# A change to a kernel

A Trainium2 kernel in Tile. Each change is traced through the code before it is run; then its result is given, and at the end why.

## The inputs

From the reference program:

~~~python
D_MODEL = 1024
BATCH = 1
SEQ = 256
DEPTH = 2
D_CONV = D_MODEL
CONV_GROUPS = 8
SHORT_CONV_K = 3
D_RNN = D_MODEL
RNN_HEADS = 4
RNN_HEAD_DIM = D_RNN // RNN_HEADS
RNN_CONV_K = 4
LRU_C = 8.0
N_BRANCH = 2
D_FF = 2816
D_IN = 3 * D_CONV + 2 * D_RNN + N_BRANCH * D_MODEL
SPLITS = (D_CONV, 2 * D_CONV, 3 * D_CONV, 3 * D_CONV + D_RNN, 3 * D_CONV + 2 * D_RNN)
ALPHA = (2.0 * DEPTH) ** 0.25
BETA = (8.0 * DEPTH) ** -0.25
LN_EPS = 1e-5
kernel_name = "hybrid_shortconv_rglru_macaron_deepnorm"
_drawn_inputs = setup_inputs
def setup_inputs(seed: int = 0) -> dict:
    key = jax.random.key(seed)
    ks = jax.random.split(key, 20)
    f32 = jnp.float32
    nrm = lambda k, shape, scale: jax.random.normal(k, shape, f32) * scale
    x = jax.random.normal(ks[0], (BATCH, SEQ, D_MODEL), f32)
    w_in = nrm(ks[1], (DEPTH, D_MODEL, D_IN), D_MODEL ** -0.5)
    b_merge = nrm(ks[2], (DEPTH, N_BRANCH * D_MODEL), 0.1)
    sc_w = nrm(ks[3], (DEPTH, SHORT_CONV_K, D_CONV), SHORT_CONV_K ** -0.5)
    rc_w = nrm(ks[4], (DEPTH, RNN_CONV_K, D_RNN), RNN_CONV_K ** -0.5)
    rc_b = nrm(ks[5], (DEPTH, D_RNN), 0.02)
    rg_w = nrm(ks[6], (DEPTH, 2, RNN_HEADS, RNN_HEAD_DIM, RNN_HEAD_DIM), RNN_HEAD_DIM ** -0.5)
    rg_b = nrm(ks[7], (DEPTH, 2, D_RNN), 0.1)
    u = jax.random.uniform(ks[8], (DEPTH, D_RNN), f32, 0.9, 0.999)
    s_a = u ** (1.0 / LRU_C)
    a_param = jnp.log(s_a) - jnp.log1p(-s_a)
    w_out_conv = nrm(ks[9], (DEPTH, D_CONV, D_MODEL), D_CONV ** -0.5)
    w_out_rnn = nrm(ks[10], (DEPTH, D_RNN, D_MODEL), D_RNN ** -0.5)
    w_o = nrm(ks[11], (DEPTH, D_MODEL, D_MODEL), BETA * D_MODEL ** -0.5)
    ffn_w1 = nrm(ks[12], (DEPTH, 2, D_MODEL, 2 * D_FF), D_MODEL ** -0.5)
    ffn_w2 = nrm(ks[13], (DEPTH, 2, D_FF, D_MODEL), BETA * D_FF ** -0.5)
    ln_g = 1.0 + nrm(ks[14], (DEPTH, 3, D_MODEL), 0.02)
    ln_b = nrm(ks[15], (DEPTH, 3, D_MODEL), 0.02)
    return {"x": x, "w_in": w_in, "b_merge": b_merge, "sc_w": sc_w, "rc_w": rc_w,
            "rc_b": rc_b, "rg_w": rg_w, "rg_b": rg_b, "a_param": a_param,
            "w_out_conv": w_out_conv, "w_out_rnn": w_out_rnn, "w_o": w_o,
            "ffn_w1": ffn_w1, "ffn_w2": ffn_w2, "ln_g": ln_g, "ln_b": ln_b}
def setup_inputs(seed=0):
    import zlib
    import numpy as np
    out = dict(_drawn_inputs(seed))
    spreads = {}
    factors = {'b_merge': 5.035, 'rc_b': 3.927, 'rg_b': 8.0}
    for name, (base, spread) in spreads.items():
        noise = np.random.default_rng([zlib.crc32(name.encode()), seed]).standard_normal(out[name].shape)
        drawn = base * np.exp(spread * noise) if base else spread * noise
        out[name] = __import__('jax').numpy.asarray(drawn.astype(out[name].dtype))
    for name, factor in factors.items():
        out[name] = (out[name] * factor).astype(out[name].dtype)
    return out
~~~

## The kernel

This version passes the check below.

~~~python
import math
from contextlib import ExitStack, nullcontext
import concourse.bass as bass
import concourse.tile as tile
from concourse import mybir
from concourse.masks import make_identity
from concourse._compat import with_exitstack
F32 = mybir.dt.float32
F32R = mybir.dt.float32r
AF = mybir.ActivationFunctionType
ALU = mybir.AluOpType
P = 128
NBUF = 6
NRAW = 4
NSLOT = 14
LAG = 3
LOOK = 6
WARM = 8
NFILL = 2
AHEAD = 400
MIX = [
    (t.rstrip("0123"), int(t[-1]) if t[-1].isdigit() else 0)
    for t in (
        "c0 x0 v0 x1 x2 x3 rg0 c1 rg1 b0 v1 rg2 b1 rg3 sqrt c2 v2 b2 c3 v3 b3 lru0 gb0 lru1 "
        "wc0 wc1 wc2 lru2 wc3 ga0 ga1 lru3 ga2 ga3 y0 y1 y2 y3 gb1 gb2 gb3 wr0 wr1 wr2 wr3"
    ).split()
]
class Unit:
    def __init__(self, srcs, shape):
        self.srcs, self.shape = srcs, shape
@with_exitstack
def trunk_kernel(
    ctx: ExitStack,
    tc: tile.TileContext,
    x: bass.AP,
    w_in: bass.AP,
    b_merge: bass.AP,
    sc_w: bass.AP,
    rc_w: bass.AP,
    rc_b: bass.AP,
    rg_w: bass.AP,
    rg_b: bass.AP,
    a_param: bass.AP,
    w_out_conv: bass.AP,
    w_out_rnn: bass.AP,
    w_o: bass.AP,
    ffn_w1: bass.AP,
    ffn_w2: bass.AP,
    ln_g: bass.AP,
    ln_b: bass.AP,
    out: bass.AP,
):
    nc = tc.nc
    _, S, D = x.shape
    DEPTH = w_in.shape[0]
    DFF = ffn_w2.shape[2]
    NT = S // P
    KD = D // P
    KF = DFF // P
    NPF = KF // 2
    ALPHA = (2.0 * DEPTH) ** 0.25
    EPS = 1e-5
    GC = math.sqrt(2.0 / math.pi)
    NPAIR = KD // 2
    const = ctx.enter_context(tc.tile_pool(name="const", bufs=1))
    praw = ctx.enter_context(tc.tile_pool(name="praw", bufs=NRAW))
    phi = ctx.enter_context(tc.tile_pool(name="phi", bufs=NBUF))
    plo = ctx.enter_context(tc.tile_pool(name="plo", bufs=NBUF))
    act = ctx.enter_context(tc.tile_pool(name="act", bufs=NSLOT))
    small = ctx.enter_context(tc.tile_pool(name="small", bufs=4))
    pw = ctx.enter_context(tc.tile_pool(name="pw", bufs=8, space=bass.MemoryType.PSUM))
    def slot(name, dt=F32):
        return act.tile([P, 2, S], dt, tag="s", name=name)
    def bank(name):
        return pw.tile([P, 512], F32, tag="w", name=name)
    def f(ap):
        return ap.bitcast(F32)
    ident = const.tile([P, P], F32, name="ident")
    xtok = const.tile([P, NT, D], F32, name="xtok")
    xh = const.tile([P, KD, S], F32R, name="xh")
    xl = const.tile([P, KD, S], F32R, name="xl")
    yh = const.tile([P, KD * S + 128], F32R, name="yh")
    yl = const.tile([P, KD * S + 128], F32R, name="yl")
    gB = const.tile([P, D], F32, name="gB")
    bB = const.tile([P, D], F32, name="bB")
    NV = 13 * KD
    O_BM, O_SC, O_RC, O_RB, O_RG, O_A = 0, 2 * KD, 5 * KD, 9 * KD, 10 * KD, 12 * KD
    vec = const.tile([P, DEPTH, NV], F32, name="vec")
    hbm = const.tile([P, DEPTH, 2 * KD], F32, name="hbm")
    hrg = const.tile([P, DEPTH, 2 * KD], F32, name="hrg")
    sp2 = const.tile([P, DEPTH, KD], F32, name="sp2")
    tiny = const.tile([P, 1], F32, name="tiny")
    mhalf = const.tile([P, 1], F32, name="mhalf")
    def load_x(hh):
        for t in range(NT):
            cols = slice(hh * 512, (hh + 1) * 512)
            nc.sync.dma_start(out=xtok[:, t, cols], in_=x[0, t * P : (t + 1) * P, cols])
    rows = []
    def load_vectors():
        r = slot("rows")[:NV, :, :P]
        for src, o, n in (
            (b_merge, O_BM, 2 * KD),
            (sc_w.rearrange("l k d -> l (k d)"), O_SC, 3 * KD),
            (rc_w.rearrange("l k d -> l (k d)"), O_RC, 4 * KD),
            (rc_b, O_RB, KD),
            (rg_b.rearrange("l k d -> l (k d)"), O_RG, 2 * KD),
            (a_param, O_A, KD),
        ):
            nc.sync.dma_start(out=r[o : o + n], in_=src.rearrange("l (r p) -> r l p", p=P))
        rows.extend(r[:, l, :] for l in range(DEPTH))
    def vectors_pe():
        ps = bank("vps")
        for l in range(DEPTH):
            nc.tensor.transpose(ps[:, l * NV : (l + 1) * NV], rows[l], ident[:NV, :NV])
        nc.scalar.copy(vec.rearrange("p l v -> p (l v)"), ps[:, : DEPTH * NV])
    def vectors_post():
        nc.vector.tensor_scalar_mul(hbm, vec[:, :, O_BM : O_BM + 2 * KD], 0.5)
        nc.vector.tensor_scalar_mul(hrg, vec[:, :, O_RG : O_RG + 2 * KD], 0.5)
        a = vec[:, :, O_A : O_A + KD]
        shp = [P, DEPTH, KD]
        t = {n: const.tile(shp, F32, name=f"sp_{n}") for n in ("na", "e", "base", "d", "q", "acc")}
        nc.vector.scalar_tensor_tensor(t["na"], a, -1.0, a, op0=ALU.mult, op1=ALU.min)
        nc.gpsimd.memset(t["base"], math.e)
        nc.gpsimd.tensor_tensor(t["e"], t["base"], t["na"], op=ALU.pow)
        nc.vector.tensor_scalar_add(t["d"], t["e"], 2.0)
        nc.vector.reciprocal(t["d"], t["d"])
        nc.vector.tensor_mul(t["d"], t["d"], t["e"])
        nc.vector.tensor_mul(t["q"], t["d"], t["d"])
        nc.vector.tensor_scalar_mul(t["acc"], t["q"], 1.0 / 19)
        for n in (17, 15, 13, 11, 9, 7, 5, 3):
            nc.vector.scalar_tensor_tensor(
                t["acc"], t["acc"], 1.0 / n, t["q"], op0=ALU.add, op1=ALU.mult
            )
        nc.vector.scalar_tensor_tensor(t["acc"], t["acc"], 1.0, t["d"], op0=ALU.add, op1=ALU.mult)
        nc.vector.tensor_scalar(t["na"], a, -1.0, 0.0, op0=ALU.mult, op1=ALU.max)
        nc.vector.scalar_tensor_tensor(
            t["na"], t["acc"], 2.0, t["na"], op0=ALU.mult, op1=ALU.add
        )
        nc.vector.tensor_scalar_mul(sp2, t["na"], 2.0)
    units = []
    last_mm = [None]
    gate = [None, 0]
    def unit(srcs, shape):
        units.append(Unit(srcs, shape))
        return units[-1]
    def unit_a(w, c0):
        return unit([(0, w[:, c0 : c0 + 256].rearrange("(k p) c -> p k c", p=P))], (KD, 256))
    def unit_b(w, q):
        return unit([(0, w[q * 256 : (q + 1) * 256, :].rearrange("(k p) c -> p k c", p=P))], (2, D))
    def unit_half(parts, h):
        n = 512 // len(parts)
        srcs = []
        for i, (w, c0) in enumerate(parts):
            s = w[h * 512 : (h + 1) * 512, c0 : c0 + n].rearrange("(k p) c -> p k c", p=P)
            srcs.append((i * n, s))
        return unit(srcs, (4, 512))
    def load_unit(u, parts=1):
        u.raw = praw.tile([P, 2048], F32, tag="raw", name="raw")
        u.hi = phi.tile([P, 2048], F32R, tag="hi", name="hi")
        u.lo = plo.tile([P, 2048], F32R, tag="lo", name="lo")
        view = lambda t: t.rearrange("p (a b) -> p a b", b=u.shape[-1])
        u.h, u.l = view(u.hi), view(u.lo)
        n = u.shape[0] // parts
        for i in range(parts):
            ks = slice(i * n, (i + 1) * n)
            for c0, src in u.srcs:
                u.load = nc.sync.dma_start(out=view(u.raw)[:, ks, c0 : c0 + src.shape[-1]], in_=src[:, ks])
    def high(u, i=0, parts=1, copy=None):
        part = slice(i * 2048 // parts, (i + 1) * 2048 // parts)
        (copy or nc.scalar.copy)(u.hi[:, part], u.raw[:, part])
    def low(u, i=0, parts=1):
        part = slice(i * 2048 // parts, (i + 1) * 2048 // parts)
        with tc.issue_after(gate[0]) if gate[1] else nullcontext():
            nc.vector.tensor_sub(u.lo[:, part], u.raw[:, part], f(u.hi[:, part]))
        gate[1] = max(gate[1] - 1, 0)
    def emit_unit(u):
        load_unit(u)
        high(u)
        low(u)
    def mm(ps, lhs, rhs, first, last):
        last_mm[0] = nc.tensor.matmul(ps, lhs, rhs, start=first, stop=last).ins
        return last_mm[0]
    def mm_cols(ps, u, c, xs, first=True, last=True):
        for k, ah, al in xs:
            mm(ps, u.h[:, k, c : c + P], ah, first and k == xs[0][0], False)
        for k, ah, al in xs:
            mm(ps, u.h[:, k, c : c + P], al, False, False)
        for k, ah, al in xs:
            mm(ps, u.l[:, k, c : c + P], ah, False, last and k == xs[-1][0])
    def row(t, k, n, shift=0):
        return t[:, shift + k * S : shift + (k + n) * S]
    def split(name, v, j=NPAIR, shift=0):
        if j < NPAIR:
            h, lo = (row(t, 2 * j, 2, shift).rearrange("p (a b) -> p a b", b=S) for t in (yh, yl))
        else:
            h, lo = slot(name + "h", F32R), slot(name + "l", F32R)
        nc.scalar.copy(h, v)
        nc.vector.tensor_sub(lo, v, f(h))
        return h, lo
    steps = []
    def step(pe=None, post=None, free=0, need=()):
        steps.append((pe, post, free, need))
    def x_pairs():
        return [(k, xh[:, k, :], xl[:, k, :]) for k in range(KD)]
    def warm_up(n):
        ps = bank("warm")
        for i in range(n):
            nc.tensor.matmul(ps, warm[:, :P], warm, start=True, stop=True)
    def turn(t, hh):
        ps = bank("xT")
        for i in range(4):
            c = 4 * hh + i
            nc.tensor.transpose(ps[:, i * P : (i + 1) * P], xtok[:, t, c * P : (c + 1) * P], ident)
        v = ps.rearrange("p (k s) -> p k s", s=P)
        dh = xh[:, 4 * hh : 4 * hh + 4, t * P : (t + 1) * P]
        dl = xl[:, 4 * hh : 4 * hh + 4, t * P : (t + 1) * P]
        nc.scalar.copy(dh, v)
        return dl, v, dh
    def rest(dl, v, dh):
        return nc.vector.tensor_sub(dl, v, f(dh))
    def transpose_x(t, hh):
        return rest(*turn(t, hh))
    def load_gb(l, n, behind):
        with tc.issue_after(behind.load.ins):
            nc.sync.dma_start(out=gB, in_=ln_g[l, n : n + 1, :].broadcast_to([P, D]))
            nc.sync.dma_start(out=bB, in_=ln_b[l, n : n + 1, :].broadcast_to([P, D]))
    def layer_norm(t, acc, c, last):
        st = small.tile([P, len(acc), 6], F32, tag="st", name="st")
        mv = small.tile([P, 2], F32, tag="mv", name="mv")
        rs = small.tile([P, 1], F32, tag="rs", name="rs")
        z = xtok[:, t, :]
        for i, (c0, n, ps) in enumerate(acc):
            zc = z[:, c0 : c0 + n]
            nc.vector.scalar_tensor_tensor(zc, ps, c, zc, op0=ALU.mult, op1=ALU.add)
            nc.vector.bn_stats(st[:, i, :], zc)
        nc.vector.bn_aggr(mv, st)
        nc.vector.tensor_scalar_add(rs, mv[:, 1:2], EPS)
        nc.gpsimd.tensor_tensor(rs, rs, mhalf, op=ALU.pow)
        for hh in range(2):
            s_ = slice(hh * 512, (hh + 1) * 512)
            nc.vector.scalar_tensor_tensor(z[:, s_], z[:, s_], mv[:, 0:1], gB[:, s_], op0=ALU.subtract, op1=ALU.mult)
            nc.vector.scalar_tensor_tensor(z[:, s_], z[:, s_], rs, bB[:, s_], op0=ALU.mult, op1=ALU.add)
            if last:
                nc.sync.dma_start(out=out[0, t * P : (t + 1) * P, s_], in_=z[:, s_])
            elif t == 0:
                transpose_x(t, hh)
    def form_b(us, stat, c, l, n, last):
        Q = len(us)
        cuts = [[(0, 512), (512, 512)] for _ in range(NT)]
        if last:
            cuts[NT - 1] = [(0, 512), (512, 256), (768, 256)]
        acc = {}
        def pe(q, t, i):
            c0, n_ = cuts[t][i]
            if q == 0:
                acc[t, i] = bank("acc")[:, :n_]
            for kk in range(2):
                sh, sl = stat(q, kk, t)
                wh, wl = us[q].h[:, kk, c0 : c0 + n_], us[q].l[:, kk, c0 : c0 + n_]
                mm(acc[t, i], sh, wh, q == 0 and kk == 0, False)
                mm(acc[t, i], sl, wh, False, False)
                mm(acc[t, i], sh, wl, False, q == Q - 1 and kk == 1)
        for q in range(Q - LAG):
            step(lambda q=q: [pe(q, t, i) for t in range(NT) for i in range(len(cuts[t]))],
                 (lambda: load_gb(l, n, us[0])) if q == 0 else None, 1, [us[q]])
        for t in range(NT):
            for i in range(len(cuts[t])):
                for q in range(Q - LAG, Q):
                    free = int(last and t == NT - 1 and i == len(cuts[t]) - 1)
                    step(lambda q=q, t=t, i=i: pe(q, t, i), None, free, [us[q]])
            def norm(t=t):
                with tc.high_priority(offset=AHEAD):
                    layer_norm(t, [(*cuts[t][i], acc[t, i]) for i in range(len(cuts[t]))], c, last)
            step(None, norm)
    def filler(us, post, tokens_first):
        ps, behind = {}, [None]
        nb = len(us) // 2
        def pe(t, b, h, lo_=0, hi_=3):
            if h == 0 and lo_ == 0:
                ps[t, b] = bank("fill")
            u, p_, o = us[2 * b + h], ps[t, b], t * P
            ks = [4 * h + kk for kk in range(4)]
            for n, (x_, w_) in list(enumerate(((xh, u.h), (xl, u.h), (xh, u.l))))[lo_:hi_]:
                for kk, k in enumerate(ks):
                    ins = mm(p_, x_[:, k, o : o + P], w_[:, kk, :], n == 0 and k == 0, n == 2 and k == KD - 1)
            behind[0] = ins
        def turn_second():
            with tc.high_priority(offset=AHEAD), tc.issue_after(behind[0]):
                transpose_x(1, 0)
                gate[:] = [transpose_x(1, 1).ins, LAG]
        def opening():
            for t in range(NT):
                ps[t, 0] = bank("fill")
            def go(h, i, act, w, last=False):
                for t in range(NT):
                    for kk in (2 * i, 2 * i + 1):
                        k = 4 * h + kk
                        first = act is xh and w is us[0].h and k == 0
                        mm(ps[t, 0], act[:, k, t * P : (t + 1) * P], w[:, kk, :], first, last and k == KD - 1)
            with tc.manual_schedule(engines={nc.tensor.engine, nc.scalar.engine, nc.vector.engine}):
                warm_up(WARM)
                xs = [turn(t, 0) for t in range(NT)]
                warm_up(WARM // 2 - 1)
                rest(*xs[0])
                for h in range(2):
                    u = us[h]
                    for i in range(2):
                        high(u, i, 2, nc.vector.tensor_copy if h + i == 0 else None)
                        go(h, i, xh, u.h)
                        if h + i == 0:
                            rest(*xs[1])
                        if (h, i) == (0, 1):
                            xs = [turn(t, 1) for t in range(NT)]
                        if h == 1 and i == 0:
                            for x_ in xs:
                                rest(*x_)
                        low(u, i, 2)
                        go(h, i, xl, u.h)
                        go(h, i, xh, u.l, last=True)
        order = [(t, b, h) for t in range(NT) for b in range(nb) for h in range(2)]
        if not tokens_first:
            step(opening, lambda: [post(t, 0, ps[t, 0]) for t in range(NT)], 2, us[:2])
            order = [(t, b, h) for b in range(1, nb) for h in range(2) for t in range(NT)]
        for i, (t, b, h) in enumerate(order):
            if tokens_first and i == len(order) // 2 - 1:
                step(lambda t=t, b=b, h=h: pe(t, b, h, 0, 2))
                step(turn_second, None, LAG)
                step(lambda t=t, b=b, h=h: pe(t, b, h, 2, 3), lambda t=t, b=b: post(t, b, ps[t, b]), 0, [us[2 * b + h]])
                continue
            step(lambda t=t, b=b, h=h: pe(t, b, h), (lambda t=t, b=b: post(t, b, ps[t, b])) if h == 1 else None,
                 int(t == 1), [us[2 * b + h]])
        step(None, lambda: nc.scalar.mul(xtok, xtok, ALPHA))
    def ffn(l, i, n, last):
        w1, w2 = ffn_w1[l, i], ffn_w2[l, i]
        hs = {}
        opens = (l, i) == (0, 0)
        nfill = NFILL if opens else 1
        fill = [unit_half([(w1, 256 * b), (w1, DFF + 256 * b)], h) for b in range(nfill) for h in range(2)]
        ga, up = {}, {}
        for j in range(nfill, NPF):
            ga[j] = unit_a(w1, 256 * j)
            up[j] = unit_a(w1, DFF + 256 * j)
        us = [unit_b(w2, q) for q in range(NPF)]
        def swish(g, u, shape, name):
            v = slot(name)
            o = v.rearrange("p a b -> p (a b)")[:, : shape]
            nc.scalar.activation(o, g, AF.Tanh, scale=0.5)
            nc.vector.scalar_tensor_tensor(o, o, 1.0, g, op0=ALU.add, op1=ALU.mult)
            nc.vector.tensor_mul(o, o, u)
            return v
        tok = {}
        def post_fill(t, b, ps):
            tok[t, b] = swish(ps[:, 0:256], ps[:, 256:512], 256, "hf")
        filler(fill, post_fill, not opens)
        def fill_transposes(b):
            ps = bank("hT")
            h, lo = slot("h0h", F32R), slot("h0l", F32R)
            for t in range(NT):
                v = tok[t, b].rearrange("p a b -> p (a b)")
                for c in range(2):
                    with tc.issue_after(last_mm[0]):
                        nc.tensor.transpose(
                            ps[:, c * S + t * P : c * S + (t + 1) * P], v[:, c * P : (c + 1) * P], ident
                        )
            p3 = ps.rearrange("p (c s) -> p c s", s=S)
            nc.scalar.copy(h, p3)
            nc.vector.tensor_sub(lo, p3, f(h))
            hs[b] = h, lo
        banks = {}
        def pe(j, which, u):
            b = bank("gu")
            banks[j, which] = b
            for c in range(2):
                mm_cols(b[:, c * S : (c + 1) * S], u, c * P, x_pairs())
        def post(j):
            v = swish(banks[j, 0], banks[j, 1], 512, "hv")
            hs[j] = split("h", v, j - 5 if 5 <= j < 9 else NPAIR, 16)
        for j in range(nfill, NPF):
            step(lambda j=j: pe(j, 0, ga[j]), None, 1, [ga[j]])
            if 1 <= j - nfill <= nfill:
                step(lambda b=j - nfill - 1: fill_transposes(b))
            step(lambda j=j: pe(j, 1, up[j]), lambda j=j: post(j), 1, [up[j]])
        form_b(us, lambda q, kk, t: [v[:, kk, t * P : (t + 1) * P] for v in hs[q]], 0.25, l, n, last)
    def mixer(l, n):
        w = w_in[l]
        fill = [unit_half([(w, 3 * D)], h) for h in range(2)]
        cols = {"c": (w, D), "v": (w, 2 * D), "b": (w, 0), "x": (w, 3 * D), "y": (w, 4 * D), "ga": (w, 5 * D), "gb": (w, 6 * D),
                "wc": (w_out_conv[l], 0), "wr": (w_out_rnn[l], 0)}
        U = {}
        for key, j in MIX:
            if key in cols and (key, j) not in (("x", 0), ("x", 1)):
                U[key, j] = unit_a(cols[key][0], cols[key][1] + 256 * j)
            elif (key, j) == ("rg", 0):
                for g in range(2):
                    U["rg", g] = unit(
                        [(0, rg_w[l, g].rearrange("h (i p) j -> p (h i) j", p=P))], (2 * NPAIR, 256)
                    )
        us = [unit_b(w_o[l], q) for q in range(NPAIR)]
        V = lambda o, c: vec[:, l, o + c : o + c + 1]
        T = {}
        B = {}
        def post_fill(t, b, ps):
            T["xt", t, b] = slot("xt").rearrange("p a b -> p (a b)")
            nc.scalar.copy(T["xt", t, b], ps)
        filler(fill, post_fill, True)
        def x_transposes(j):
            B["x", j] = bank("x")
            for c in range(2):
                for t in range(NT):
                    o = (j % 2) * 256 + c * P
                    with tc.issue_after(last_mm[0]):
                        nc.tensor.transpose(
                            B["x", j][:, c * S + t * P : c * S + (t + 1) * P], T["xt", t, j // 2][:, o : o + P], ident
                        )
        def proj(key, j):
            b = bank(key)
            B[key, j] = b
            for c in range(2):
                mm_cols(b[:, c * S : (c + 1) * S], U[key, j], c * P, x_pairs())
        def ch(b, c):
            return b[:, c * S : (c + 1) * S]
        def post_x(j):
            ps, xc = B["x", j], slot("xc")
            for c in range(2):
                g = 2 * j + c
                nc.scalar.activation(
                    xc[:, c, :], ch(ps, c), AF.Identity, scale=V(O_RC + 3 * KD, g), bias=V(O_RB, g)
                )
                for d in (1, 2, 3):
                    nc.vector.scalar_tensor_tensor(
                        xc[:, c, d:], ch(ps, c)[:, : S - d], V(O_RC + (3 - d) * KD, g), xc[:, c, d:],
                        op0=ALU.mult, op1=ALU.add,
                    )
            T["xc", j] = xc
            with tc.high_priority(offset=AHEAD):
                T["xs", j] = split("xc", xc, j)
        def post_c(j):
            T["cs", j] = slot("cs")
            nc.scalar.copy(T["cs", j].rearrange("p a b -> p (a b)"), B["c", j])
        def post_v(j):
            cv, o = T["cs", j], slot("cvc")
            flat = cv.rearrange("p a b -> p (a b)")
            nc.vector.tensor_mul(flat, flat, B["v", j])
            for c in range(2):
                g = 2 * j + c
                nc.scalar.activation(o[:, c, :], cv[:, c, :], AF.Copy, scale=V(O_SC + 2 * KD, g))
                for d in (1, 2):
                    nc.vector.scalar_tensor_tensor(
                        o[:, c, d:], cv[:, c, : S - d], V(O_SC + (2 - d) * KD, g), o[:, c, d:],
                        op0=ALU.mult, op1=ALU.add,
                    )
            T["cvc", j] = o
        def post_b(j):
            o = T["cvc", j].rearrange("p a b -> p (a b)")
            nc.vector.tensor_mul(o, o, B["b", j])
            T["yc", j] = split("yc", T["cvc", j], j)
        def rg(g, hd):
            b = bank("rg")
            B["rg", g] = b
            h, lo = T["xs", hd]
            for c in range(2):
                mm_cols(ch(b, c), U["rg", g], c * P, [(2 * hd + i, h[:, i, :], lo[:, i, :]) for i in range(2)])
        def post_rg(hd):
            ti, s = slot("ti"), slot("s")
            for c in range(2):
                ck = 2 * hd + c
                nc.scalar.activation(
                    ti[:, c, :], ch(B["rg", 0], c), AF.Tanh, scale=0.5, bias=hrg[:, l, ck : ck + 1]
                )
            for c in range(2):
                ck = 2 * hd + c
                nc.scalar.activation(
                    s[:, c, :], ch(B["rg", 1], c), AF.Tanh, scale=0.5, bias=hrg[:, l, KD + ck : KD + ck + 1]
                )
            for c in range(2):
                ck = 2 * hd + c
                sp = sp2[:, l, ck : ck + 1]
                nc.scalar.activation(s[:, c, :], s[:, c, :], AF.Tanh, scale=sp, bias=sp)
            xc = T["xc", hd]
            nc.vector.scalar_tensor_tensor(xc, ti, 1.0, xc, op0=ALU.add, op1=ALU.mult)
            T["s", hd] = s
        def sqrt_all():
            for hd in range(NPAIR):
                T["y", hd] = slot("y")
                nc.scalar.activation(T["y", hd], T["s", hd], AF.Sqrt, bias=tiny)
        def lru(hd):
            s, y, e = T["s", hd], T["y", hd], T["xc", hd]
            d, q, a = slot("d"), slot("q"), slot("a")
            nc.scalar.activation(q, y, AF.Square)
            nc.vector.scalar_tensor_tensor(d, s, 1.0, y, op0=ALU.add, op1=ALU.mult)
            nc.vector.reciprocal(d, d)
            nc.vector.tensor_add(q, q, s)
            nc.vector.tensor_mul(q, q, d)
            nc.scalar.activation(a, q, AF.Square)
            nc.vector.scalar_tensor_tensor(a, s, 1.0, a, op0=ALU.add, op1=ALU.mult)
            nc.scalar.activation(a, a, AF.Copy, scale=-0.5, bias=1.0)
            nc.vector.tensor_mul(q, q, e)
            nc.vector.tensor_copy(q[:, :, 0:1], e[:, :, 0:1])
            for c in range(2):
                nc.vector.tensor_tensor_scan(d[:, c, :], a[:, c, :], q[:, c, :], 0.0, op0=ALU.mult, op1=ALU.add)
            T["h", hd] = d
        def post_y(j):
            ps, v = B["y", j], slot("gv")
            o = v.rearrange("p a b -> p (a b)")
            nc.scalar.activation(o, ps, AF.Square)
            nc.scalar.activation(o, o, AF.Copy, scale=0.044715, bias=1.0)
            nc.vector.tensor_mul(o, o, ps)
            nc.scalar.activation(o, o, AF.Tanh, scale=GC)
            nc.vector.scalar_tensor_tensor(o, o, 1.0, ps, op0=ALU.add, op1=ALU.mult)
            nc.vector.tensor_mul(v, v, T["h", j])
            T["yr", j] = split("yr", v, j)
        def gate(key, j, o):
            t = slot(key)
            for c in range(2):
                ck = o + 2 * j + c
                nc.scalar.activation(
                    t[:, c, :], ch(B[key, j], c), AF.Tanh, scale=0.5, bias=hbm[:, l, ck : ck + 1]
                )
            T[key, j] = t
        def out_proj(key, src, j):
            b = bank(key)
            B[key, j] = b
            xs = [(k, row(yh, k, 1), row(yl, k, 1)) for k in range(KD)]
            for c in range(2):
                for part in (xs,) if src == "yc" else (xs[: KD - 2], xs[KD - 2 :]):
                    mm_cols(ch(b, c), U[key, j], c * P, part, part[0][0] == 0, part[-1][0] == KD - 1)
        def post_wc(j):
            T["ya", j] = slot("ya")
            nc.scalar.copy(T["ya", j].rearrange("p a b -> p (a b)"), B["wc", j])
        def post_ga(j):
            gate("ga", j, 0)
            y = T["ya", j]
            nc.vector.scalar_tensor_tensor(y, T["ga", j], 1.0, y, op0=ALU.add, op1=ALU.mult)
        def post_gb(j):
            gate("gb", j, KD)
        def post_wr(j):
            m = T["gb", j]
            t = m.rearrange("p a b -> p (a b)")
            nc.vector.scalar_tensor_tensor(t, t, 1.0, B["wr", j], op0=ALU.add, op1=ALU.mult)
            nc.vector.scalar_tensor_tensor(m, m, 0.25, T["ya", j], op0=ALU.mult, op1=ALU.add)
            T["m", j] = split("m", m)
        post = {"x": post_x, "c": post_c, "v": post_v, "b": post_b, "rg": post_rg, "y": post_y, "wc": post_wc,
                "ga": post_ga, "gb": post_gb, "wr": post_wr}
        for key, j in MIX:
            after = lambda key=key, j=j: post[key](j)
            if key == "sqrt":
                step(None, sqrt_all)
            elif key == "lru":
                step(None, lambda j=j: lru(j))
            elif key == "x" and j < 2:
                step(lambda j=j: x_transposes(j), after)
            elif key == "rg":
                step(lambda j=j: (rg(0, j), rg(1, j)), after, 2 * int(j == NPAIR - 1), [U["rg", 0], U["rg", 1]])
            elif key in ("wc", "wr"):
                src = {"wc": "yc", "wr": "yr"}[key]
                step(lambda key=key, j=j, src=src: out_proj(key, src, j), after, 1, [U[key, j]])
            else:
                step(lambda key=key, j=j: proj(key, j), after, 1, [U[key, j]])
        form_b(us, lambda q, kk, t: [v[:, kk, t * P : (t + 1) * P] for v in T["m", q]], 0.5, l, n, False)
    for l in range(DEPTH):
        ffn(l, 0, 0, False)
        mixer(l, 1)
        ffn(l, 1, 2, l == DEPTH - 1)
    nc.scalar.preload_act_table(AF.Tanh)
    make_identity(nc, ident)
    warm = act.tile([P, 2 * S], F32R, tag="s", name="warm")
    nc.vector.memset(f(warm), 1.0)
    nc.vector.memset(tiny, 1e-30)
    nc.vector.memset(mhalf, -0.5)
    for hh in range(2):
        load_x(hh)
        load_unit(units[hh], 2)
    done, freed = 2, 0
    for i, (pe, post, free, need) in enumerate(steps):
        while i and done < min(len(units), freed + LOOK):
            emit_unit(units[done])
            done += 1
            if done == 4:
                load_vectors()
        if pe:
            pe()
        if post:
            post()
        freed += free
        if i == 2:
            vectors_pe()
            vectors_post()
_INS = ["x", "w_in", "b_merge", "sc_w", "rc_w", "rc_b", "rg_w", "rg_b", "a_param",
        "w_out_conv", "w_out_rnn", "w_o", "ffn_w1", "ffn_w2", "ln_g", "ln_b"]
_OUTS = [((1, 256, 1024), "float32")]
def kernel(**inputs):
    import numpy as _np
    import concourse.bacc as _bacc
    import concourse.tile as _tile
    from concourse import mybir as _mybir
    from concourse.bass_utils import run_bass_kernel_spmd as _run
    nc = _bacc.Bacc("TRN2", target_bir_lowering=False, num_devices=1)
    arrays, args = {}, []
    for name in _INS:
        a = _np.ascontiguousarray(inputs[name])
        arrays[f"in_{name}_dram"] = a
        args.append(nc.dram_tensor(f"in_{name}_dram", a.shape, _mybir.dt.from_np(a.dtype), kind="ExternalInput").ap())
    for i, (shape, dtype) in enumerate(_OUTS):
        dt = _mybir.dt.from_np(_np.dtype(dtype))
        args.append(nc.dram_tensor(f"out_{i}_dram", shape, dt, kind="ExternalOutput").ap())
    with _tile.TileContext(nc) as tc:
        trunk_kernel(tc, *args)
    r = _run(nc, [arrays], core_ids=[0])
    got = tuple(r.results[0][f"out_{i}_dram"] for i in range(len(_OUTS)))
    return got[0]
~~~

## The check

Each version is built for the chip and then run in the instruction-level simulator with its race detector on. The run must end, and the outputs must be finite and agree with the reference within bounds. A version can fail by a data race, a semaphore race, a deadlock, NaN or inf, wrong values, a read of memory that it has not written, or a refusal by the build. The simulator fills memory that was never written with NaN and refuses most reads of bytes that still belong to an earlier tile. Tile gives a tile its slot at its first write; tiles of one tag take their slots in the order in which the code first writes them, while other ready work may be reordered; a deadlock over slots is found when the kernel is built.

## Change 1, to the kernel above

~~~diff
--- before.py
+++ after.py
@@ -11,8 +11,10 @@
 ALU = mybir.AluOpType
 P = 128
 NBUF = 6
-NRAW = 4
-NSLOT = 14
+NRAW = 3
+NSLOT = 15
+PAD = 128
+OFF = 112
 LAG = 3
 LOOK = 6
 WARM = 8
@@ -21,13 +23,13 @@
 MIX = [
     (t.rstrip("0123"), int(t[-1]) if t[-1].isdigit() else 0)
     for t in (
-        "c0 x0 v0 x1 x2 x3 rg0 c1 rg1 b0 v1 rg2 b1 rg3 sqrt c2 v2 b2 c3 v3 b3 lru0 gb0 lru1 "
-        "wc0 wc1 wc2 lru2 wc3 ga0 ga1 lru3 ga2 ga3 y0 y1 y2 y3 gb1 gb2 gb3 wr0 wr1 wr2 wr3"
+        "c0 x0 x1 v0 x2 x3 rg0 c1 rg1 b0 v1 rg2 b1 rg3 sqrt c2 v2 b2 c3 v3 b3 lru0 lru1 "
+        "wc0 wc1 wc2 lru2 wc3 ga0 ga1 lru3 ga2 ga3 y0 y1 y2 y3 gb2 gb3 gb0 gb1 wr0 wr1 wr2 wr3"
     ).split()
 ]
 class Unit:
     def __init__(self, srcs, shape):
-        self.srcs, self.shape = srcs, shape
+        self.srcs, self.shape, self.off = srcs, shape, 0
 @with_exitstack
 def trunk_kernel(
     ctx: ExitStack,
@@ -153,11 +155,13 @@
         for i, (w, c0) in enumerate(parts):
             s = w[h * 512 : (h + 1) * 512, c0 : c0 + n].rearrange("(k p) c -> p k c", p=P)
             srcs.append((i * n, s))
-        return unit(srcs, (4, 512))
+        u = unit(srcs, (4, 512))
+        u.off = OFF
+        return u
     def load_unit(u, parts=1):
         u.raw = praw.tile([P, 2048], F32, tag="raw", name="raw")
-        u.hi = phi.tile([P, 2048], F32R, tag="hi", name="hi")
-        u.lo = plo.tile([P, 2048], F32R, tag="lo", name="lo")
+        u.hi = phi.tile([P, 2048 + PAD], F32R, tag="hi", name="hi")[:, u.off : u.off + 2048]
+        u.lo = plo.tile([P, 2048 + PAD], F32R, tag="lo", name="lo")[:, u.off : u.off + 2048]
         view = lambda t: t.rearrange("p (a b) -> p a b", b=u.shape[-1])
         u.h, u.l = view(u.hi), view(u.lo)
         n = u.shape[0] // parts
@@ -244,7 +248,7 @@
                 nc.sync.dma_start(out=out[0, t * P : (t + 1) * P, s_], in_=z[:, s_])
             elif t == 0:
                 transpose_x(t, hh)
-    def form_b(us, stat, c, l, n, last):
+    def form_b(us, stat, c, l, n, last, between=None):
         Q = len(us)
         cuts = [[(0, 512), (512, 512)] for _ in range(NT)]
         if last:
@@ -263,6 +267,8 @@
         for q in range(Q - LAG):
             step(lambda q=q: [pe(q, t, i) for t in range(NT) for i in range(len(cuts[t]))],
                  (lambda: load_gb(l, n, us[0])) if q == 0 else None, 1, [us[q]])
+            if q == 1 and between:
+                step(between)
         for t in range(NT):
             for i in range(len(cuts[t])):
                 for q in range(Q - LAG, Q):
@@ -340,7 +346,8 @@
         for j in range(nfill, NPF):
             ga[j] = unit_a(w1, 256 * j)
             up[j] = unit_a(w1, DFF + 256 * j)
-        us = [unit_b(w2, q) for q in range(NPF)]
+        qs = list(range(nfill, NPF - LAG)) + list(range(nfill)) + list(range(NPF - LAG, NPF))
+        us = [unit_b(w2, q) for q in qs]
         def swish(g, u, shape, name):
             v = slot(name)
             o = v.rearrange("p a b -> p (a b)")[:, : shape]
@@ -377,18 +384,19 @@
             hs[j] = split("h", v, j - 5 if 5 <= j < 9 else NPAIR, 16)
         for j in range(nfill, NPF):
             step(lambda j=j: pe(j, 0, ga[j]), None, 1, [ga[j]])
-            if 1 <= j - nfill <= nfill:
-                step(lambda b=j - nfill - 1: fill_transposes(b))
             step(lambda j=j: pe(j, 1, up[j]), lambda j=j: post(j), 1, [up[j]])
-        form_b(us, lambda q, kk, t: [v[:, kk, t * P : (t + 1) * P] for v in hs[q]], 0.25, l, n, last)
+        def first_blocks():
+            for b in range(nfill):
+                fill_transposes(b)
+        form_b(us, lambda q, kk, t: [v[:, kk, t * P : (t + 1) * P] for v in hs[qs[q]]], 0.25, l, n, last, first_blocks)
     def mixer(l, n):
         w = w_in[l]
-        fill = [unit_half([(w, 3 * D)], h) for h in range(2)]
+        fill = [unit_half([(w, 6 * D)], h) for h in range(2)]
         cols = {"c": (w, D), "v": (w, 2 * D), "b": (w, 0), "x": (w, 3 * D), "y": (w, 4 * D), "ga": (w, 5 * D), "gb": (w, 6 * D),
                 "wc": (w_out_conv[l], 0), "wr": (w_out_rnn[l], 0)}
         U = {}
         for key, j in MIX:
-            if key in cols and (key, j) not in (("x", 0), ("x", 1)):
+            if key in cols and (key, j) not in (("gb", 0), ("gb", 1)):
                 U[key, j] = unit_a(cols[key][0], cols[key][1] + 256 * j)
             elif (key, j) == ("rg", 0):
                 for g in range(2):
@@ -400,17 +408,17 @@
         T = {}
         B = {}
         def post_fill(t, b, ps):
-            T["xt", t, b] = slot("xt").rearrange("p a b -> p (a b)")
-            nc.scalar.copy(T["xt", t, b], ps)
+            T["gt", t] = slot("gt").rearrange("p a b -> p (a b)")
+            nc.scalar.copy(T["gt", t], ps)
         filler(fill, post_fill, True)
-        def x_transposes(j):
-            B["x", j] = bank("x")
+        def gb_transposes(j):
+            B["gb", j] = bank("gb")
             for c in range(2):
                 for t in range(NT):
                     o = (j % 2) * 256 + c * P
                     with tc.issue_after(last_mm[0]):
                         nc.tensor.transpose(
-                            B["x", j][:, c * S + t * P : c * S + (t + 1) * P], T["xt", t, j // 2][:, o : o + P], ident
+                            B["gb", j][:, c * S + t * P : c * S + (t + 1) * P], T["gt", t][:, o : o + P], ident
                         )
         def proj(key, j):
             b = bank(key)
@@ -547,8 +555,8 @@
                 step(None, sqrt_all)
             elif key == "lru":
                 step(None, lambda j=j: lru(j))
-            elif key == "x" and j < 2:
-                step(lambda j=j: x_transposes(j), after)
+            elif key == "gb" and j < 2:
+                step(lambda j=j: gb_transposes(j), after)
             elif key == "rg":
                 step(lambda j=j: (rg(0, j), rg(1, j)), after, 2 * int(j == NPAIR - 1), [U["rg", 0], U["rg", 1]])
             elif key in ("wc", "wr"):
@@ -576,7 +584,8 @@
             emit_unit(units[done])
             done += 1
             if done == 4:
-                load_vectors()
+                with tc.high_priority(offset=AHEAD), tc.issue_after(units[3].load.ins):
+                    load_vectors()
         if pe:
             pe()
         if post:
~~~

### Trace

1. Hunks, in diff order.
- Constants: tag `raw` goes from 4 to 3 buffers and tag `s` from 14 to 15; `PAD` and `OFF` are new.
- `MIX`: x1 moves before v0. gb0 and gb1 move behind gb2 and gb3.
- `Unit.off`, `unit_half`, `load_unit`: hi/lo tiles are 2176 elements wide, viewed at 0 or 112.
- `form_b`: a `between` step after q == 1.
- `ffn`: the `w2` order is `qs`, and `fill_transposes` moves into `form_b`.
- `mixer`: the fill computes gb columns 0..511 into `gt` tiles. x0 and x1 become projections and gb0/gb1 become transposes.
- Main loop: `load_vectors` runs at high priority behind `units[3].load.ins`.

2. SBUF bytes per partition. The const pool holds ident 512, xtok/xh/xl 24576, yh/yl 17408, gB/bB 8192, vec 832, hbm/hrg/sp2 320, tiny/mhalf 64 (padded), and six sp tiles 384, which makes 52288. raw is 3*8192 = 24576. hi and lo are 12*8704 = 104448. `s` is 15*2048 = 30720. small is 4*(96+32+32) = 640. The total is 212672. The Trainium skill's SBUF page gives about 208 KiB usable, 212992 bytes, so it fits. The old total is also 212672: 32768+98304+28672 equals 24576+104448+30720.

3. Does the offset view stay in bounds? 112 + 2048 = 2160 ≤ 2176. The byte offset 448 is a multiple of 4, so element alignment holds. `high`, `low`, `u.h` and `u.l` all derive from the sliced view, so writers and readers agree.

4. Does the reordered `w2` keep its pairs? With nfill = 2, `qs` = 2..7, 0, 1, 8, 9, 10. With nfill = 1 it is 1..7, 0, 8, 9, 10. The weights are `unit_b(w2, q) for q in qs` and the activations are `hs[qs[q]]`, so the same block meets on both sides. `hs[0]` is first read at index 6 or 7, after `first_blocks` behind index 1. Every index occurs once, so the sum is complete.

5. `s` slots in the ffn. With nfill = 2, at `post(10)` there are tok 4, hs[2..4] 6, hs[9] 2, v 1, and h/lo 2, which makes 15. Blocks 5..8 go to yh/yl rows. With nfill = 1: tok 2, hs[1..4] 8, hs[9] 2, v 1, h/lo 2, again 15. Both fit exactly. In `form_b`, q = 0 and 1 free four slots, after which the h0h/h0l pairs need 2 or 4. PSUM holds at most 5 acc banks plus hT, under 8.

6. `load_vectors`: its DMAs are on sync, the engine of `units[3].load.ins`, and unit 3 has been emitted when done is 4. The rows tile is read by `vectors_pe` at i == 2. The first write still comes after the two opening tok tiles, and nothing those need waits on rows. This closes.

7. Unit supply in the mixer. `U` now makes units for x0 and x1 and skips gb0 and gb1, and the `gb` branch with j < 2 matches. The rg pair stays held over c1, b0, v1 and b1: two held plus four ahead is six buffers. With three raw buffers, a raw tile is freed by its own high and low, which wait only for earlier work.

8. Rows of yh/yl in the mixer: x1 writes rows 2..3 earlier, and yc0 overwrites rows 0..1 at b0, after rg0 has read them. yc1 comes after rg1. The values stay right.

9. `s` slots in the mixer. Who frees `gt`? `gb_transposes(0)` reads columns 0..255 of both tiles and `gb_transposes(1)` reads 256..511. Both stand after gb3, so two slots are held from the fill until then. The old `xt` pair was freed at x1.
- fill: 2. c0: 3. x0, x1: 5. v0: cvc0 makes 6, cs0 goes, 5. x2, x3: 7.
- rg0: ti and s make 9, ti goes, 8. c1: 9. rg1: 11, then 10.
- b0: yc0 goes to rows, cvc0 goes, 9. v1: 10, then 9. rg2: 11, then 10. b1: 9. rg3: 11, then 10.
- What remains is gt 2, xc 4, s 4. `sqrt_all` adds y0..y3: 14.
- c2: cs2 makes 15.
- v2: `nc.scalar.activation(o[:, c, :], cv[:, c, :], AF.Copy, ...)` reads cs2 and first writes cvc2: a 16th slot out of 15.

10. Was the old code this tight? At the same point it held xc 4 + s 4 + y 4 + cs2 + cvc2 = 14, equal to its `NSLOT`. At lru0 it held 12, then q 13, d 14; y0 is released after d's write, and a takes its place: 14. The counting method agrees with a version that passes. The change adds two long-lived tiles and only one slot.

11. Can any of the 15 be released before cvc2 is written? Each s and y waits for its lru. `lru(0)` first writes q, a later tile of the same tag, so it stands behind cvc2. Each xc is last read in lru through `e`. cs2 is read by the very instructions that write cvc2. That leaves gt.

12. Can the gb transposes move ahead? They carry `tc.issue_after(last_mm[0])`, where last_mm is gb3's last matmul. Their banks come after those of wc0..wc3 on tag `w`. wc0..wc3 read all yh rows, including yc2, which is split from cvc2; c3's copy needs cs3, behind cvc2, and b2, v3 and b3 are read together with cvc2, cs3 and cvc3: these eight banks are all of tag `w`, and none is released before cvc2. So gt's release waits for cvc2, and cvc2 waits for a slot: a cycle.

13. The cycle holds on every schedule, since first writes of a tag follow code order and high priority adds no slot. It occurs in layer 0's mixer. The remaining places (offset views, w2 order, vector loads, ffn slots) closed. The forecast is a slot deadlock found while the kernel is built, at `cvc` of v2.

Verdict before the run: it deadlocks (chance of passing: 4 in 100).

### Result

The version deadlocked.

~~~text
DeadlockException: Deadlock detected!
Tile cvc_2792 (needed by I-2794, InstActivation from kernel.py::454) is waiting for a slot of tag 's' of pool 'act' (bufs=15); all of that tag's slots are held by cs_2735, gt_1864, gt_1897, s_2317, s_2409, s_2565, s_2658, xc_2012, xc_2078, xc_2207, xc_2273, y_2678, y_2680, y_2682, y_2684.
Tile hi_3124 (needed by I-3127, InstTensorCopy from kernel.py::174) is waiting for a slot of tag 'hi' (without tag= or offset=, a tile's tag is its name) of pool 'phi' (bufs=6); all of that tag's slots are held by hi_2738, hi_2801, hi_2859, hi_2916, hi_2979, hi_3037.
Tile ga_3315 (needed by I-3316, InstMatmult from kernel.py::185) is waiting for a slot of tag 'w' of pool 'pw' (bufs=8); all of that tag's slots are held by b_2806, b_2984, c_2864, v_2921, wc_3072, wc_3129, wc_3186, wc_3258.
Tile raw_3309 (needed by I-3312, InstDMACopy from kernel.py::171) is waiting for a slot of tag 'raw' (without tag= or offset=, a tile's tag is its name) of pool 'praw' (bufs=3); all of that tag's slots are held by raw_3123, raw_3180, raw_3237.
If the tiles on a line above must be live at the same time, raise bufs= for their tag or give some of them another tag.
  line 615, in kernel: with _tile.TileContext(nc) as tc:
~~~

## Trying a fix

Steps 9 to 12 found it: cvc_2792 is the sixteenth tile, and gt_1864 and gt_1897 sit among the 15 holders of tag s. The hi, w and raw lines queue behind it. The gate columns need 4096 bytes outside act; gB is idle until load_gb.

~~~diff
--- before.py
+++ after.py
@@ -409,5 +409,5 @@
         B = {}
         def post_fill(t, b, ps):
-            T["gt", t] = slot("gt").rearrange("p a b -> p (a b)")
+            T["gt", t] = gB[:, t * 512 : (t + 1) * 512]
             nc.scalar.copy(T["gt", t], ps)
         filler(fill, post_fill, True)
~~~

Without the two gt tiles, v2 peaks at 14 of 15 slots, and so does lru0; SBUF use is unchanged. The new risk is sharing gB: the copies must wait for the preceding layer norm's reads, and load_gb must wait for both gb transposes. Those accesses are in that program order, so Tile's dependencies cover them without a cycle. Later slot or queue trouble in layer 1, which the build never reached, remains possible. Chance of passing: 86 in 100.

The patched version passed the check.

The run confirms that the build now orders the whole kernel and that the values agree; the patched version was not run on a chip. The patch cures the fault: `gt` leaves tag `s`. It adds two orderings: the copies follow the preceding norm's reads of `gB`, and `load_gb` follows both gb transposes. That the other three lines "queue behind it" is likely, not stated by the message.

## Why change 1 failed

The deciding rule is the check's: tiles of one tag are first written in the order in which the code writes them. So `q` of `lru(0)`, the first new tile there, cannot pass `cvc` to free an `s` or a `y`, although `sqrt_all` has already taken its four slots.

Before the change, the c2/v2 lines were protected by the early last read of `xt`: that pair ended at x1, well before `sqrt`, so the tag reached 4+4+4+2 = 14 of 14.

On a chip. The build stops while the instructions are being ordered, so no program exists and nothing reaches a chip.

The trace in hindsight. The trace's forecast was right. Step 9 decided it: its running count reaches 15 before `cvc2`. Steps 11 and 12 turn the full tag into a cycle, by showing that neither `lru` nor the gb transposes can free a slot first.

Step 10 recounts to 14 in the earlier kernel at both v2 and lru0, and the patched version has the same two counts, with one slot to spare.

The patched version keeps the offset views, the three `raw` buffers, the `qs` order, the late `fill_transposes` and the moved `load_vectors`, and none of these failed the check.

To carry over. When a change makes tiles of a shared tag live longer, recount that tag at every first write up to their new last read, and compare with its bufs. A count above bufs is only a wait where some holder can be released without the waiting tile or a later one of the tag; it is a deadlock where none can. When such tiles move into a standing buffer instead, check in program order that its earlier reads come before their first write and its next load after their last read.
